# A change to a kernel

A Trainium2 kernel in raw Bass. Each change is traced through the code before it is run; then its result is given, and at the end why.

## The inputs

From the reference program:

~~~python
D_MODEL = 1024
BATCH = 1
SEQ = 1024
DEPTH = 1
DEC_BATCH = 8
DEC_SEQ = 16
PAST_LEN = 1024
CHUNK = 64
Q_BLOCK = 128
HGRN_DK = 128
HGRN_DV = 128
HGRN_HEADS = D_MODEL // HGRN_DK
DIFF_DH = 64
DIFF_HEADS = D_MODEL // (2 * DIFF_DH)
DIFF_SCALE = DIFF_DH ** -0.5
MEM_LEN = 256
MEM_HEADS = 4
MEM_DH = D_MODEL // MEM_HEADS
REL_BUCKETS = 32
REL_MAX_DIST = 128
D_FF = 256 * ((8 * D_MODEL // 3 + 255) // 256)
FFN_CONV = 3
N_BRANCH = 3
BRANCH_W = D_MODEL
RMS_EPS = 1e-6
IN_WIDTHS = (HGRN_HEADS * HGRN_DK, HGRN_HEADS * HGRN_DK, HGRN_HEADS * HGRN_DV, HGRN_HEADS * HGRN_DV,
             DIFF_HEADS * 2 * DIFF_DH, DIFF_HEADS * 2 * DIFF_DH, DIFF_HEADS * 2 * DIFF_DH,
             MEM_HEADS * MEM_DH, N_BRANCH * D_MODEL)
IN_COLS = sum(IN_WIDTHS)
kernel_name = "hybrid_stream_hgrn2_diffattn_step"
_drawn_inputs = setup_inputs
def setup_inputs(seed: int = 0) -> dict:
    key = jax.random.key(seed)
    ks = jax.random.split(key, 32)
    def nrm(k, shape, scale):
        return scale * jax.random.normal(k, shape, jnp.float32)
    return {
        "x_prompt": nrm(ks[0], (BATCH, SEQ, D_MODEL), 1.0),
        "x_sample": nrm(ks[1], (DEC_BATCH, DEC_SEQ, D_MODEL), 1.0),
        "mem_prompt": nrm(ks[2], (BATCH, MEM_LEN, D_MODEL), 1.0),
        "cache_diff_k": nrm(ks[3], (DEPTH, DEC_BATCH, DIFF_HEADS, PAST_LEN, 2 * DIFF_DH), 1.0),
        "cache_diff_v": nrm(ks[4], (DEPTH, DEC_BATCH, DIFF_HEADS, PAST_LEN, 2 * DIFF_DH), 1.0),
        "cache_mem_k": nrm(ks[5], (DEPTH, DEC_BATCH, MEM_HEADS, MEM_LEN, MEM_DH), 1.0),
        "cache_mem_v": nrm(ks[6], (DEPTH, DEC_BATCH, MEM_HEADS, MEM_LEN, MEM_DH), 1.0),
        "state_hgrn": nrm(ks[7], (DEPTH, DEC_BATCH, HGRN_HEADS, HGRN_DK, HGRN_DV), 0.5),
        "state_ffn_conv": nrm(ks[8], (DEPTH, DEC_BATCH, FFN_CONV - 1, 2 * D_FF), 1.0),
        "rel_bias": nrm(ks[9], (REL_BUCKETS, DIFF_HEADS), 0.5),
        "hgrn_lb_logits": nrm(ks[10], (DEPTH + 1, HGRN_HEADS * HGRN_DK), 1.0),
        "norm_attn": 1.0 + nrm(ks[11], (DEPTH, D_MODEL), 0.05),
        "w_in": nrm(ks[12], (DEPTH, D_MODEL, IN_COLS), D_MODEL ** -0.5),
        "hgrn_onorm": 1.0 + nrm(ks[13], (DEPTH, HGRN_DV), 0.05),
        "diff_lambda": nrm(ks[14], (DEPTH, 4, DIFF_DH), 0.1),
        "diff_subln": 1.0 + nrm(ks[15], (DEPTH, 2 * DIFF_DH), 0.05),
        "mem_norm": 1.0 + nrm(ks[16], (DEPTH, D_MODEL), 0.05),
        "w_mem_kv": nrm(ks[17], (DEPTH, D_MODEL, 2 * MEM_HEADS * MEM_DH), D_MODEL ** -0.5),
        "w_branch": nrm(ks[18], (DEPTH, N_BRANCH, BRANCH_W, D_MODEL), BRANCH_W ** -0.5),
        "w_out": nrm(ks[19], (DEPTH, D_MODEL, D_MODEL), D_MODEL ** -0.5),
        "norm_ffn": 1.0 + nrm(ks[20], (DEPTH, D_MODEL), 0.05),
        "w_up": nrm(ks[21], (DEPTH, D_MODEL, 2 * D_FF), D_MODEL ** -0.5),
        "conv_w": nrm(ks[22], (DEPTH, FFN_CONV, 2 * D_FF), FFN_CONV ** -0.5),
        "conv_b": nrm(ks[23], (DEPTH, 2 * D_FF), 0.02),
        "w_down": nrm(ks[24], (DEPTH, D_FF, D_MODEL), D_FF ** -0.5),
        "norm_final": 1.0 + nrm(ks[25], (D_MODEL,), 0.05),
    }
def setup_inputs(seed=0):
    import zlib
    import numpy as np
    out = dict(_drawn_inputs(seed))
    spreads = {}
    factors = {'hgrn_onorm': 3.449, 'conv_b': 4.292, 'diff_subln': 3.769, 'cache_mem_k': 2.784}
    for name, (base, spread) in spreads.items():
        noise = np.random.default_rng([zlib.crc32(name.encode()), seed]).standard_normal(out[name].shape)
        drawn = base * np.exp(spread * noise) if base else spread * noise
        out[name] = jnp.asarray(drawn.astype(out[name].dtype))
    for name, factor in factors.items():
        out[name] = (out[name] * factor).astype(out[name].dtype)
    return out
~~~

## The kernel

This version passes the check below. Parts that the changes do not touch are left out, as marked.

~~~python
import math
from contextlib import ExitStack
import concourse.bass as bass
from concourse import mybir
F32 = mybir.dt.float32
F32R = mybir.dt.float32r
U32 = mybir.dt.uint32
ALU = mybir.AluOpType
ACT = mybir.ActivationFunctionType
AX = mybir.AxisListType
ds = bass.ds
P = 128
D = 1024
KT = D // P
SEQ, DEC_B, DEC_S, PAST = 1024, 8, 16, 1024
ROWS = SEQ + DEC_B * DEC_S
NT = ROWS // P
PT = SEQ // P
NC, CW = 3, ROWS // 3
# ... lines 20 to 22 left out
DFF = 2816
FT = DFF // P
# ... lines 25 to 34 left out
class Count:
    def __init__(self, eng, sem):
        self.eng, self.sem, self.base, self.k, self.i, self.per = eng, sem, 0, 0, 0, 0
# ... lines 38 to 45 left out
    def done(self, ins):
        self.k += 1
        ins.then_inc(self.sem, 1)
        self.eng.wait_ge(self.sem, self.i * self.per + (self.base + self.k))
class Program:
# ... lines 51 to 62 left out
    def early_sem(self, name):
        self.early.append(self.nc.alloc_semaphore(name=name))
        return self.early[-1]
    def setup(self):
        nc = self.nc
        self.wst = self.sb("weight_stage", [P, 2, D])
        self.whi = self.sb("weight_hi", [P, 2, D], F32R)
        self.wlo = self.sb("weight_lo", [P, 2, D], F32R)
# ... lines 71 to 83 left out
    def load_w(self, sp, view, j, i=0, per=0):
# ... lines 85 to 88 left out
    def round_w(self, act, j, i=0, per=0):
        n = self.w + j
        act.wait_ge(self.w_dma[n % 2], i * (8 * per) + 16 * (n // 2 + 1))
        act.activation(self.whi[:, n % 2, :], self.wst[:, n % 2, :], ACT.Copy).then_inc(self.w_hi, 1)
    def rest_w(self, pool, j, i=0, per=0):
        n = self.w + j
        pool.wait_ge(self.w_hi, i * per + (n + 1))
        pool.tensor_tensor(self.wlo[:, n % 2, :], self.wst[:, n % 2, :], self.whi[:, n % 2, :].bitcast(F32),
                           ALU.subtract).then_inc(self.w_lo, 1)
    def w_parts(self, pe, j, i=0, per=0):
        n = self.w + j
        pe.wait_ge(self.w_lo, i * per + (n + 1))
        v = [t[:, n % 2, :].rearrange("p (k n) -> p k n", n=P) for t in (self.whi, self.wlo)]
        return v[0], v[1]
    def take(self, pe, k, i=0, per=0):
        r = self.r + k
        pe.wait_ge(self.free[r % 2], i * (per // 2) + (r // 2 + 1))
        return self.psum[r % 2]
    def ready(self, eng, k, i=0, per=0):
        r = self.r + k
        eng.wait_ge(self.full, i * per + (r + 1))
# ... lines 110 to 112 left out
    def gemm_t(self, pe, out, w, x, width=ROWS):
        (wh, wl), (xh, xl) = w, x
        n = width // NC if width == ROWS else width
        for k in range(KT):
            for c in range(width // n):
                cols = slice(c * n, (c + 1) * n)
                o = out[:, c, 0:n]
                pe.matmul(o, wh[:, k, :], xh[:, k, cols], start=(k == 0), stop=False)
                pe.matmul(o, wh[:, k, :], xl[:, k, cols], start=False, stop=False)
                last = pe.matmul(o, wl[:, k, :], xh[:, k, cols], start=False, stop=(k == KT - 1))
# ... lines 123 to 125 left out
    def gemm_piece(self, pe, out, w, x, c):
        (wh, wl), (xh, xl) = w, x
        cols = slice(c * CW, (c + 1) * CW)
        for k in range(KT):
            pe.matmul(out, wh[:, k, :], xh[:, k, cols], start=(k == 0), stop=False)
            pe.matmul(out, wh[:, k, :], xl[:, k, cols], start=False, stop=False)
            last = pe.matmul(out, wl[:, k, :], xh[:, k, cols], start=False, stop=(k == KT - 1))
        return last
    def gemm_rows(self, pe, out, w, x, nt=NT):
        (wh, wl), (xh, xl) = w, x
        for t in range(nt):
            rows = slice(t * P, (t + 1) * P)
            o = out[:, t // TPC, (t % TPC) * P:(t % TPC + 1) * P]
            for k in range(KT):
                pe.matmul(o, xh[:, k, rows], wh[:, k, :], start=(k == 0), stop=False)
                pe.matmul(o, xl[:, k, rows], wh[:, k, :], start=False, stop=False)
                last = pe.matmul(o, xh[:, k, rows], wl[:, k, :], start=False, stop=(k == KT - 1))
# ... lines 143 to 148 left out
    def w_in(self, block, i=0, per=0):
        w = self.x["w_in"][0].rearrange("(k p) n -> p k n", p=P)
# ... lines 151 to 153 left out
def norm_phase(g):
# ... lines 155 to 159 left out
    xr = g.sb("x_rows", [P, XT, D], ctx=ctx)
    sq = g.sb("x_squares", [P, D], ctx=ctx)
# ... lines 162 to 192 left out
    with nc.Block() as block:
        @block.sync
        def _(sp):
# ... lines 196 to 205 left out
            g.load_w(sp, g.w_in(W_HF), 0)
# ... lines 207 to 209 left out
            g.load_w(sp, g.w_in(W_HQ), 1)
# ... lines 211 to 216 left out
            g.load_w(sp, g.w_in(W_HI), 2)
            for t in range(NT, XT):
                load_x(t)
            g.load_w(sp, g.w_in(W_HG), 3)
            for t in range(NT, XT):
                sp.wait_ge(g.free[(g.r + t) % 2], (g.r + t) // 2 + 2)
                cols = slice((t - NT) * P, (t - NT + 1) * P)
                sp.dma_start(g.s["y_branch"][2].rearrange("k p n -> p k n")[:, :, cols], tmp[:, t % 2])\
# ... lines 225 to 274 left out
        def _(dve):
# ... lines 276 to 285 left out
            def rest(t):
                dve.wait_ge(h_hi, t + 1)
                cols = slice(t * P, (t + 1) * P)
                dve.tensor_tensor(g.hlo[:, :, cols], tmp[:, t % 2], g.hhi[:, :, cols].bitcast(F32), ALU.subtract)\
# ... lines 290 to 305 left out
            for n in range(2):
                dve.tensor_tensor(lbl[:, n, :], lbl[:, n, :], lbm[:], ALU.subtract).then_inc(lb_sub, 1)
# ... lines 308 to 323 left out
        def _(pool):
            pool.wait_ge(base_s, 3)
            for t in range(NT):
                pool.wait_ge(summed, t + 1)
                v = rs[:, t:t + 1]
                g.pool.done(pool.tensor_scalar(v, ss[:, t:t + 1], 1.0 / D, EPS, ALU.mult, ALU.add))
# ... lines 330 to 332 left out
            for t in range(NT, XT):
                pool.wait_ge(summed, t + 1)
                v = rs[:, t:t + 1]
                g.pool.done(pool.tensor_scalar(v, ss[:, t:t + 1], 1.0 / D, EPS, ALU.mult, ALU.add))
# ... lines 337 to 378 left out
class Results:
    def __init__(self, g, names):
        self.g, self.k, self.n, self.base = g, {n: k for k, n in enumerate(names)}, len(names), g.r
# ... lines 382 to 384 left out
    def take(self, pe, n, i=0):
        r = self.base + self.k[n]
        pe.wait_ge(self.g.free[r % 2], i * (self.n // 2) + (r // 2 + 1))
        return self.g.psum[r % 2]
    def ready(self, eng, n, i=0, ahead=0):
        eng.wait_ge(self.g.full, self.full_value(n, i, ahead))
# ... lines 391 to 396 left out
    def wait_freed(self, eng, n, i=0, back=0):
        eng.wait_ge(*self.freed_value(n, i, back))
def flat(ap):
    return ap.rearrange("p a n -> p (a n)")
def hgrn_phase(g):
# ... lines 402 to 430 left out
    near = [t[:, 0:D].rearrange("p (h n) -> p h n", h=4) for t in (gt0, gt1)]
    bn = vv[:, 0:D].rearrange("p (h n) -> p h n", h=HEADS)
# ... lines 433 to 436 left out
    NW = 6
# ... lines 438 to 453 left out
    with nc.Block() as block:
        @block.sync
        def _(sp):
# ... lines 457 to 476 left out
            def head(i, forget, query, values, after, last=False):
                g.load_w(sp, g.w_in(W_GL, i, 2), W_G0, i, NW)
# ... lines 479 to 484 left out
                g.load_w(sp, g.w_in(W_GL + 1, i, 2), W_G1, i, NW)
# ... lines 486 to 508 left out
            with sp.Fori(0, HEADS - 1) as i:
                head(i, *(g.w_in(n + 1, i, 1) for n in (W_HF, W_HQ, W_HI, W_HG)))
            head(HEADS - 1, g.w_in(W_DQ), g.w_in(W_DK), g.w_in(W_DV), g.w_in(W_DQ + 1), last=True)
# ... lines 512 to 595 left out
        def _(dve):
# ... lines 597 to 601 left out
            def difference(l, i, ahead=0):
# ... lines 603 to 608 left out
                dve.tensor_tensor(d, b, ref, ALU.subtract).then_inc(d_r, 1)
# ... lines 610 to 665 left out
            def head(i, last=False):
                for l in range(LEVELS):
# ... lines 668 to 670 left out
                    if l == 0:
                        for a, z, w in ((0, SEQ, P), (SEQ, ROWS, DEC_S)):
                            b, d = (t[:, a:z].rearrange("p (c n) -> p c n", n=w) for t in (bb, kd))
                            dve.tensor_tensor(d, b[:, :, w - 1:w].to_broadcast(list(b.shape)), b, ALU.subtract)\
# ... lines 675 to 764 left out
                def take(n):
                    ps = R.take(pe, n, i)
                    if n in riders:
                        p, c = riders[n]
                        w = g.w_parts(pe, p, i, NW)
                        return ps, g.gemm_piece(pe, ps[:, 3, 0:CW], w, (g.hhi, g.hlo), c)
                    return ps, None
# ... lines 772 to 865 left out
def diff_phase(g):
# ... lines 867 to 911 left out
    NW = 4
    first = 3
    before = Results(g, ["V"])
# ... lines 915 to 927 left out
    with nc.Block() as block:
        @block.sync
        def _(sp):
# ... lines 931 to 934 left out
            g.load_w(sp, g.w_in(W_DK + 1), 4)
# ... lines 936 to 942 left out
            def load_k(i, b):
# ... lines 944 to 948 left out
                blocks = kd[b, ds(i, 1)].rearrange("h (j r) d -> r (h j) d", r=32)
                for q in range(P // 32):
                    sp.dma_start(kbuf[slot][q * 32:(q + 1) * 32, :].rearrange("r (j c) -> r j c", c=32),
                                 blocks[:, :, q * 32:(q + 1) * 32]).then_inc(kc_in[slot], 16)
# ... lines 953 to 992 left out
            def vg(i):
                return g.w_in(W_DV + 1, i, 1), g.w_in(W_GL + 16, i, 1)
            def qk(i):
                return g.w_in(W_DQ + 2, i, 1), g.w_in(W_DK + 2, i, 1)
# ... lines 997 to 1000 left out
            head(HEADS - 2, vg(HEADS - 2) + (g.w_in(W_MQ), g.w_in(W_MQ + 1)))
            head(HEADS - 1, (g.w_in(W_MQ + 2), g.w_in(W_GL + 16 + HEADS - 1), g.w_in(W_MQ + 3), wk[0]), last=True)
# ... lines 1003 to 1120 left out
        def _(dve):
# ... lines 1122 to 1133 left out
            g.dve.done(dve.tensor_tensor(nlam[:], lsum[:, 1:2], lsum[:, 0:1], ALU.subtract))
# ... lines 1135 to 1211 left out
            dve.tensor_tensor(mlo, hmem, mhi.bitcast(F32), ALU.subtract).then_inc(mlo_r, 1)
# ... lines 1213 to 1247 left out
        def _(pe):
            def head(i):
                def take(n):
                    return R.take(pe, n, i)
                def ride(a, b):
                    for step in range(a, b):
                        piece, at = divmod(step, STEPS)
                        p, c = divmod(piece, NC)
                        if at == 0 or step == a:
                            wh, wl = g.w_parts(pe, first + p, i, NW)
# ... lines 1258 to 1260 left out
                        w, x = ((wh, g.hhi), (wh, g.hlo), (wl, g.hhi))[part]
# ... lines 1262 to 1369 left out
MEM_BLOCK = 32
def load_mem_k(g, sp, i, streams):
    for b in streams:
        blocks = g.x["cache_mem_k"][0, b, i:i + 1].rearrange("h (r j) (c n) -> r (h j c) n", r=MEM_BLOCK, c=2)
        for q in range(P // MEM_BLOCK):
            sp.dma_start(g.mem_kc[q * MEM_BLOCK:(q + 1) * MEM_BLOCK, b].rearrange("r c (j n) -> r (c j) n", n=MEM_BLOCK),
                         blocks[:, :, q * MEM_BLOCK:(q + 1) * MEM_BLOCK]).then_inc(g.mem_kc_in[b // 4], 16)
# ... lines 1377 to 1380 left out
def mem_phase(g):
# ... lines 1382 to 1407 left out
    W = {name: n for n, name in enumerate(
        ["Q3"] + [name for i in range(MH)
                  for name in [f"{what}{i}" for what in ("KA", "KB", "VA", "VB")] + [f"Q{q}" for q in made[i]]]
# ... lines 1411 to 1413 left out
    R = Results(g, ["Q3"] + [f"{n}{i}" for i, order in enumerate(orders) for n in order.split()])
# ... lines 1415 to 1421 left out
    with nc.Block() as block:
        @block.sync
        def _(sp):
            def wkv(v, n, i):
                w = g.x["w_mem_kv"][0].rearrange("(k p) n -> p k n", p=P)
                return w[:, :, ds(i * MD + (v * D + n * P), P)]
# ... lines 1428 to 1439 left out
            for i in range(MH):
                last = i == MH - 1
                views = [wkv(1, n ^ swapped[i], i) for n in range(2)]
                for n, name in enumerate(("VA", "VB")):
                    g.load_w(sp, views[n], W[f"{name}{i}"])
                following = [(g.w_in(W_MQ + q), W[f"Q{q}"]) for q in made[i]]
# ... lines 1446 to 1471 left out
        def _(act):
# ... lines 1473 to 1475 left out
            def sample_queries(i):
                for n, q in enumerate(queries[i % 2]):
# ... lines 1478 to 1484 left out
            def head(i):
# ... lines 1486 to 1560 left out
                if len(made[i]) > 1:
                    ps = ready("X")
                    for n, (q, c) in enumerate(pair):
# ... lines 1564 to 1577 left out
        def _(dve):
# ... lines 1579 to 1587 left out
            def y0_lo(k):
                dve.wait_ge(g.yhi_r, k + 1)
                dve.tensor_tensor(g.hlo[:, k, :], y0[k], g.hhi[:, k, :].bitcast(F32), ALU.subtract)\
                    .then_inc(g.ylo_r, 1)
            def head(i):
                last = i == MH - 1
                def sample_shift():
                    s = flat(R.ready(dve, f"SL{i}"))[:, 0:2 * MEM].rearrange("p (a n) -> p a n", n=MEM)
                    g.dve.done(dve.tensor_reduce(ms[:, 0:2], s, AX.X, ALU.max))
                    dve.tensor_tensor(s, s, ms[:, 0:2].unsqueeze(2).to_broadcast([P, 2, MEM]), ALU.subtract)\
# ... lines 1598 to 1634 left out
        def _(pe):
            pe.wait_ge(*g.mem_lo)
            def head(i):
                def query(ps, bank, q, c):
                    return g.gemm_piece(pe, ps[:, bank, 0:CW], g.w_parts(pe, W[f"Q{q}"]), (g.hhi, g.hlo), c)
                def take(n):
                    ps = R.take(pe, f"{n}{i}")
                    if n in riders[i]:
                        return ps, query(ps, 3, *riders[i][n])
                    return ps, None
# ... lines 1645 to 1652 left out
                def values(ps):
                    for name in ("VA", "VB"):
                        g.w_parts(pe, W[f"{name}{i}"])
                    wh, wl = (t[:].rearrange("p n (k c) -> p k n c", c=P) for t in (g.whi, g.wlo))
                    for t in range(MT):
                        rows_t = slice(t * P, (t + 1) * P)
                        o = ps[:, 2, t * MD:(t + 1) * MD].rearrange("p (n c) -> p n c", c=P)
                        for k in range(KT):
                            pe.matmul(o, mhi[:, k, rows_t], wh[:, k], start=(k == 0), stop=False)
                            pe.matmul(o, mlo[:, k, rows_t], wh[:, k], start=False, stop=False)
                            ins = pe.matmul(o, mhi[:, k, rows_t], wl[:, k], start=False, stop=(k == KT - 1))
# ... lines 1664 to 1741 left out
                if len(made[i]) > 1:
                    ps, _ = take("X")
                    for n, (q, c) in enumerate(pair):
# ... lines 1745 to 1755 left out
HR = ROWS // 2
# ... lines 1757 to 1769 left out
class Turn:
    def __init__(self, n0, i=0):
        self.n0, self.i = n0, i
    def wait(self, eng, sem, per, k):
        const = self.n0 * per + k
        if const > 0:
            eng.wait_ge(sem, self.i * (4 * per) + const)
    def pair(self, d, at=0):
        return ds(self.i * 4 + (self.n0 + d + at), 1)
def ffn_phase(g, mt, vec, gcol, room, off, at_end):
# ... lines 1780 to 1788 left out
    KH = KT // 2
    PART = KH * HR * 4
# ... lines 1791 to 1793 left out
    part_at = [off["x"] + n * PART for n in range(8)] + [off["y"] + n * PART for n in range(6)]
    quads = ("A12", "A11", "S1", "S2", "S4", "S3", "A22")
    X = {q: tuple(at(f"{q}_{what}", [P, KH, HR], F32R, part_at[2 * n + m]) for m, what in enumerate(("hi", "lo")))
         for n, q in enumerate(quads)}
    X["A21"] = tuple(at(f"A21_{what}", [P, KH, HR], F32R, part_at[10 + m]) for m, what in enumerate(("hi", "lo")))
    rs_row = at("x2_rstd", [P, ROWS], F32, part_at[6])
    rs = rs_row[:].rearrange("p (h n) -> p h n", h=2)
    mv = mt[:].rearrange("p k (h n) -> p k h n", h=2)
    class Bin:
        def __init__(self, start, size):
            self.next, self.end = start, start + size
        def take(self, name, shape, dt=F32):
            size = 4 * math.prod(shape[1:])
            t = at(name, shape, dt, self.next)
            self.next += -(-size // 32) * 32
            assert self.next <= self.end, name
            return t
    early = Bin(off["room"], room)
    gate0 = early.take("up_gate0", [P, EXT])
    value = early.take("up_value", [P, EXT])
    set1g, set1v = (early.take(n, [P, D]) for n in ("weight_stage_gate", "weight_stage_value"))
    t13, t2b, t4b = (at(n, [P, D // 2], F32, off["m"] + (2 * k + 1) * HR * 4)
                     for k, n in enumerate(("combination_1_3", "combination_2", "combination_4")))
    late = Bin(off["m"] + KH * ROWS * 4, KH * ROWS * 4)
# ... lines 1818 to 1822 left out
    S = {n: g.sem(n) for n in (
        "products_done", "operand_hi", "operand_lo", "combined_1", "combined_2", "combined_3", "combined_4",
# ... lines 1825 to 1828 left out
    prod, hi_r, lo_r = S["products_done"], S["operand_hi"], S["operand_lo"]
    pair_in = [[g.sem(f"{what}_weights{n}_in") for what in ("gate", "value")] for n in range(2)]
    ORDER = ("P1", "P5", "P6", "P3", "P7", "P2", "P4")
    def number(n, op):
        if (n, op) == (0, "P2"):
            return 4
        return 7 * n - 2 + ORDER.index(op) - (1 if n == FT - 1 and op == "P4" else 0)
    def wait_op(eng, sem, t, d, op):
        t.wait(eng, sem, 7, number(t.n0 + d, op) + 1 - 7 * t.n0)
    def slot(q):
        s = q % 4
        return tuple(w[:, s // 2, s % 2 * (D // 2):(s % 2 + 1) * (D // 2)] for w in (g.whi, g.wlo))
    def blocks(m):
        sg, sv = sets[m % 2]
        h = D // 2
        return {"B11": sg[:, 0:h], "B21": sg[:, h:D], "B12": sv[:, 0:h], "B22": sv[:, h:D],
                "T1": t13[:], "T3": t13[:], "T2": t2b[:], "T4": t4b[:]}
    SOURCE = {"P2": "B21", "P1": "B11", "P5": "T1", "P6": "T2", "P3": "B22", "P7": "T3", "P4": "T4"}
    COMBINED = {"P5": "combined_1", "P6": "combined_2", "P7": "combined_3", "P4": "combined_4"}
# ... lines 1848 to 1857 left out
        return acc[:, :, 0:256], acc[:, 1, 256:320].rearrange("p (b s) -> p b s", s=DEC_S)
    def column(t, d, half, j):
        return vec[:, t.pair(d, half * FT), :].rearrange("p a n -> p (a n)")[:, j:j + 1]
    def operand_hi(act, t, d, op):
        q = number(t.n0 + d, op)
        m = t.n0 + d + (op == "P2")
        if op in COMBINED:
            t.wait(act, S[COMBINED[op]], 1, d)
        else:
# ... lines 1867 to 1878 stand in the diff
        m = t.n0 + d
        cols = ds(t.i * (4 * P) + (half * DFF + m * P), P)
        sp.dma_start(sets[m % 2][half], w_views[:, :, cols]).then_inc(pair_in[m % 2][half], 16)
    def first_loads(sp):
        t = Turn(0)
        sp.wait_ge(g.w_lo, w_end)
        for d in range(2):
            load_pair(sp, t, d, 0)
            load_pair(sp, t, d, 1)
    def f_rows(t, d):
        return g.s["y_branch"].rearrange("n k p r -> (n k) p r")[t.pair(d)].rearrange("a p r -> p (a r)")
    def store_f(eng, t, d):
        t.wait(eng, S["gated_product"], 1, d + 1)
        eng.dma_start(f_rows(t, d)[:, 0:SEQ], cg[:, 0:SEQ]).then_inc(S["ffn_stored"], 16)
        eng.dma_start(f_rows(t, d)[:, SEQ:ROWS].rearrange("p (b s) -> p b s", s=DEC_S),
                      streams(cg)[:, :, 0:DEC_S]).then_inc(S["ffn_stored"], 16)
    def turns(eng, turn):
        for n in range(1, 2):
            turn(Turn(n), n)
        with eng.Fori(0, (FT - 6) // 4) as i:
# ... lines 1899 to 1902 left out
    ready_x = ((S["quadrant_lo"], 7 * KH),)
    class Down:
        pass
    dn = Down()
    dn.S = {n: g.sem(n) for n in (
        "down_step", "down_w_hi", "down_w_lo", "down_f_hi", "down_f_lo", "spare_full", "spare_free", "tile_full",
        "tile_out", "x3_squares", "x3_rstd", "y_ready", "x2_in", "x2_rows", "norm_final_in")}
    dn.new_out = [g.sem(f"new_rows{n}_out") for n in range(2)]
    dn.w_in = [g.sem(f"down_w{n}_in") for n in range(3)]
# ... lines 1912 to 1930 stand in the diff
    STEPS = 3 * FT
    TILE_SLOTS = ((3, 0, 1), (2, 3, 0), (1, 2, 3))
    SPARE_SLOT = (2, 1, 0)
    uses = [("x", 0), ("x", 1), ("x", 2)] + [("new", q) for q in range(6)] + [("x", n) for n in range(3, NT)]
    use_after = {}
    for u, (what, n) in enumerate(uses):
        if what == "x":
            use_after.setdefault(n // 3 * FT + (3, 6, 9)[n % 3], []).append(u)
        else:
            use_after.setdefault(11 + n, []).append(u)
    X_USE = {n: u for u, (what, n) in enumerate(uses) if what == "x"}
    TOTAL = 4 + 7 * (FT - 1)
    def load_step(sp, s):
# ... lines 1944 to 1956 stand in the diff
        else:
            sp.wait_ge(prod, TOTAL)
        sp.dma_start(dn.x2t[:], g.s["gates"][0:KT].rearrange("k p n -> p k n")[:, :, gi * RG:(gi + 1) * RG])\
            .then_inc(dn.S["x2_in"], 16)
    def store_y(sp, n):
        sp.wait_ge(dn.S["y_ready"], n + 1)
        out = g.o["y_prompt"][0, n * P:(n + 1) * P, :] if n < PT else g.o["y_sample"].rearrange("b s d -> (b s) d")
        sp.dma_start(out, dn.rows[:, n % 6, :]).then_inc(dn.y_out[n % 6], 16)
    def sync(sp):
        t = Turn(0)
        sp.wait_ge(lo_r, 4)
        load_pair(sp, t, 2, 0)
        load_pair(sp, t, 2, 1)
        def turn(t, n):
            if n <= FT - 3:
# ... lines 1972 to 1982 stand in the diff
            .then_inc(dn.S["norm_final_in"], 16)
        for s in range(3, STEPS):
            load_step(sp, s)
            gi, k = s // FT, s % FT
            if k == 6 and gi:
                for n in range(3 * gi - 3, 3 * gi):
                    store_y(sp, n)
            if k == 12 and gi < 2:
                load_x2(sp, gi + 1)
        for n in range(NT - 3, NT):
            store_y(sp, n)
        for n in range(6):
            sp.wait_ge(dn.y_out[n], 16 * len(range(n, NT, 6)))
        for n in range(2):
            sp.wait_ge(dn.new_out[n], 3 * 32)
    def down_hi(act, s):
# ... lines 1999 to 2007 stand in the diff
        gi = n // 3 if what == "x" else 0
        ps = bank[SPARE_SLOT[gi]]
        if what == "x":
            if n >= 6:
                act.wait_ge(dn.y_out[n % 6], 16 * (n // 6))
            act.activation(dn.rows[:, n % 6, :].rearrange("p (a n) -> p a n", a=2), ps, ACT.Copy)\
                .then_inc(dn.S["spare_free"], 1)
        else:
# ... lines 2016 to 2021 left out
            cols = slice(n * 8 * P, n * 8 * P + width)
            act.dma_start(g.o["conv_prompt"][0, 0][:, cols], dn.orow[0:PAD, n % 2, 0:width])\
                .then_inc(dn.new_out[n % 2], 16)
            act.dma_start(g.o["conv_sample"][0].rearrange("b j n -> (b j) n")[:, cols],
# ... lines 2026 to 2032 left out
    def scalar(act):
        t0 = Turn(0)
# ... lines 2035 to 2038 left out
        def m2(t, d):
            wait_op(act, prod, t, d - 1, "P2")
            t.wait(act, S["tap2_gate"], 1, d - 1)
            t.wait(act, S["new_gate"], 1, d - 1)
            copy_out(gates[(t.n0 + d) % 2], 0, acc(t.n0 + d - 1, "P2")).then_inc(S["m2_out"], 1)
        def m1(t):
            wait_op(act, prod, t, 0, "P1")
            copy_out(gates[t.n0 % 2], 1, acc(t.n0, "P1")).then_inc(S["m1_out"], 1)
# ... lines 2047 to 2050 left out
        def first_out(p):
            act.wait_ge(prod, p + 1)
# ... lines 2053 to 2094 left out
        pads(t0, 0, 0)
        pads(t0, 0, 1)
        quad_hi("A22", lambda j: mv[:, KH + j, 1], S["normed"], 2 * KH)
        first_out(0)
        quad_hi("A21", lambda j: mv[:, j, 1], S["normed"], 3 * KH)
        first_out(1)
        quad_hi("S1", lambda j: mv[:, j, 1], S["sum_1"], 0)
        first_out(2)
        operand_hi(act, t0, 0, "P2")
# ... lines 2104 to 2119 stand in the diff
            m1(t)
            news(t, -1, 0)
            operand_hi(act, t, 0, "P7")
            if n < FT - 1:
                operand_hi(act, t, 0, "P2")
            silu(t, -1)
            if n < FT - 1:
                pads(t, 1, 0)
            pads(t, 0, 1)
            operand_hi(act, t, 0, "P4")
            if n < FT - 1:
# ... lines 2131 to 2138 stand in the diff
                m2(t, 1)
                operand_hi(act, t, 1, "P6")
        turns(act, turn)
# ... lines 2142 to 2148 stand in the diff
            down_hi(act, s)
            gi, k = s // FT, s % FT
            if k == 2 and gi:
                for n in range(3 * gi - 3, 3 * gi):
                    squares(act, n)
            for u in use_after.get(s - 2, ()):
                spare_out(act, u)
        for n in range(NT - 3, NT):
            squares(act, n)
    def combine(dve, t, d, which):
        n = t.n0 + d
        b = blocks(n)
        def slot_free(op):
            if n > 1:
                wait_op(dve, lo_r, t, d - 1, op)
            else:
                dve.wait_ge(S["quadrant_lo"], 5 * KH)
        if which == 1:
# ... lines 2167 to 2169 left out
            dve.tensor_tensor(t13[:], b["B12"], b["B11"], ALU.subtract).then_inc(S["combined_1"], 1)
        elif which == 2:
            t.wait(dve, S["combined_1"], 1, d)
            slot_free("P6")
            dve.tensor_tensor(t2b[:], b["B22"], t13[:], ALU.subtract).then_inc(S["combined_2"], 1)
        elif which == 3:
            wait_op(dve, lo_r, t, d, "P5")
            t.wait(dve, S["combined_2"], 1, d)
            dve.tensor_tensor(t13[:], b["B22"], b["B12"], ALU.subtract).then_inc(S["combined_3"], 1)
        else:
            t.wait(dve, S["combined_2"], 1, d)
            slot_free("P4")
            dve.tensor_tensor(t4b[:], b["B21"], t2b[:], ALU.subtract).then_inc(S["combined_4"], 1)
# ... lines 2183 to 2185 left out
    def taps(dve, t, d, half):
        src, dst = (gates[(t.n0 + d) % 2], cg) if half == 0 else (value, cv)
        what = ("gate", "value")[half]
        for j in (1, 2):
            t.wait(dve, S[f"tap{j - 1}_{what}"], 1, d + 1)
            dve.scalar_tensor_tensor(dst[:, 0:CONV], src[:, j:j + CONV], column(t, d, half, NST + j),
                                     dst[:, 0:CONV], ALU.mult, ALU.add).then_inc(S[f"tap{j}_{what}"], 1)
# ... lines 2193 to 2202 left out
    def c11(dve, t):
        gate = gates[t.n0 % 2]
        t.wait(dve, S["m1_out"], 1, 0)
        add_out(dve, "c11_out", gate, 0, held(gate, 0), acc_parts(acc(t.n0, "P1")))
    def u2_u4(dve, t):
        gate = gates[t.n0 % 2]
        wait_op(dve, prod, t, 0, "P6")
        add_out(dve, "u2_out", gate, 1, held(gate, 1), acc_parts(acc(t.n0, "P6")))
        t.wait(dve, S["u2_out"], 1, 0)
        t.wait(dve, S["new_value"], 1, 0)
        add_out(dve, "u4_out", value, 0, held(gate, 1), acc_parts(acc(t.n0, "P5")))
    def c22_u3_c12(dve, t):
        gate = gates[t.n0 % 2]
        wait_op(dve, prod, t, 0, "P7")
        t.wait(dve, S["u4_out"], 1, 0)
        add_out(dve, "c22_out", value, 1, held(value, 0), acc_parts(acc(t.n0, "P7")))
        add_out(dve, "u3_out", gate, 1, held(gate, 1), acc_parts(acc(t.n0, "P7")))
        add_out(dve, "c12_out", value, 0, held(value, 0), acc_parts(acc(t.n0, "P3")))
    def c21(dve, t, d):
        gate = gates[(t.n0 + d) % 2]
        wait_op(dve, prod, t, d, "P4")
        t.wait(dve, S["u3_out"], 1, d)
# ... lines 2225 to 2231 stand in the diff
            dve.wait_ge(dn.S["down_step"], FT * (n // 3 + 1))
        else:
            dve.wait_ge(dn.S["tile_full"], n // 3 * 2 + n % 3 + 1)
        dve.wait_ge(dn.S["spare_free"], X_USE[n] + 1)
        x = dn.rows[:, n % 6, :].rearrange("p (a n) -> p a n", a=2)
        dve.tensor_tensor(x, x, bank[TILE_SLOTS[n // 3][n % 3]], ALU.add).then_inc(dn.S["tile_out"], 1)
    def y_rows(dve, n):
        dve.wait_ge(dn.S["x3_rstd"], n + 1)
        x = dn.rows[:, n % 6, :]
        dve.scalar_tensor_tensor(x, x, dn.rs[:, n:n + 1], dn.grow[:], ALU.mult, ALU.mult)\
            .then_inc(dn.S["y_ready"], 1)
    def vector(dve):
        t0 = Turn(0)
# ... lines 2245 to 2247 left out
        def quad_lo(q, j, src, hi_at):
            dve.wait_ge(S["quadrant_hi"], hi_at + j + 1)
            dve.tensor_tensor(X[q][1][:, j, :], src, X[q][0][:, j, :].bitcast(F32), ALU.subtract)\
# ... lines 2251 to 2254 left out
        for n, (quad, k, h) in enumerate(order):
            if n + 1 < len(order):
                normed(*order[n + 1][1:])
            quad_lo(quad, n % KH, mv[:, k, h], n // KH * KH)
        for j in range(KH):
            dve.wait_ge(S["normed"], 3 * KH + j + 1)
            dve.wait_ge(S["quadrant_lo"], KH + j + 1)
            dve.tensor_tensor(mv[:, j, 0], mv[:, j, 0], mv[:, j, 1], ALU.subtract).then_inc(S["sum_3"], 1)
        for j in range(KH):
            dve.wait_ge(S["quadrant_lo"], 3 * KH + j + 1)
            dve.tensor_tensor(mv[:, j, 1], mv[:, j, 1], mv[:, KH + j, 1], ALU.add).then_inc(S["sum_1"], 1)
        for j in range(KH):
# ... lines 2267 to 2283 stand in the diff
        taps(dve, t0, 0, 1)
        combine(dve, t0, 1, 4)
        combine(dve, t0, 1, 3)
        def turn(t, n):
            if n > 1:
                c21(dve, t, -1)
            c11(dve, t)
            taps(dve, t, -1, 0)
            if n < FT - 1:
                combine(dve, t, 1, 1)
                combine(dve, t, 1, 2)
            u2_u4(dve, t)
            product(dve, t, -1)
            if n < FT - 1:
# ... lines 2298 to 2305 stand in the diff
        turns(dve, turn)
# ... lines 2307 to 2313 stand in the diff
            gi, k = s // FT, s % FT
            if k == 2 and gi:
                for n in range(3 * gi - 3, 3 * gi):
                    tile_out(dve, n)
            down_f_lo(dve, s)
            if k == 4 and gi:
                for n in range(3 * gi - 3, 3 * gi):
                    y_rows(dve, n)
        tile_out(dve, NT - 3)
        tile_out(dve, NT - 2)
        y_rows(dve, NT - 3)
        tile_out(dve, NT - 1)
        y_rows(dve, NT - 2)
        y_rows(dve, NT - 1)
    def gpsimd(pool):
# ... lines 2329 to 2345 stand in the diff
            if n < FT - 1:
                operand_lo(pool, t, 0, "P2")
            operand_lo(pool, t, 0, "P4")
            if n < FT - 1:
                operand_lo(pool, t, 1, "P1")
# ... lines 2351 to 2360 stand in the diff
            if k == 2 and gi:
                for n in range(3 * gi - 3, 3 * gi):
                    rstd(n)
        for n in range(NT - 3, NT):
            rstd(n)
    def first_parts_act(act):
        for q, name in enumerate(PLAIN):
            act.wait_ge(pair_in[0][q // 2], 16)
            act.activation(slot(q)[0], blocks(0)[name], ACT.Copy).then_inc(hi_r, 1)
    def first_parts_pool(pool):
        for q, name in enumerate(PLAIN):
            pool.wait_ge(hi_r, q + 1)
            hi, lo = slot(q)
            pool.tensor_tensor(lo, blocks(0)[name], hi.bitcast(F32), ALU.subtract).then_inc(lo_r, 1)
    def tensor(pe):
        t0 = Turn(0)
        def steps(out, q, quad, first, last_one, arriving=None, at=0):
            wh, wl = (w.rearrange("p (k n) -> p k n", n=P) for w in slot(q))
            xh, xl = X[quad]
            for k in range(KH):
                if arriving is not None:
                    pe.wait_ge(arriving, at + k + 1)
                for b, (c, n) in enumerate(CHUNKS):
                    o, cols = out[:, b, 0:n], slice(c, c + n)
                    pe.matmul(o, wh[:, k, :], xh[:, k, cols], start=(k == 0 and first), stop=False)
                    pe.matmul(o, wh[:, k, :], xl[:, k, cols], start=False, stop=False)
                    last = pe.matmul(o, wl[:, k, :], xh[:, k, cols], start=False, stop=(k == KH - 1 and last_one))
            return last
        def plain(p, quads, arriving=(None, None), at=(0, 0)):
            q = p % 2 * 2
            pe.wait_ge(lo_r, q + 1)
            steps(bank[p], q, quads[0], True, False, arriving[0], at[0])
            pe.wait_ge(lo_r, q + 2)
            steps(bank[p], q + 1, quads[1], False, True, arriving[1], at[1]).then_inc(prod, 1)
        def run(t, op, quad, arriving=None, at=0):
            wait_op(pe, lo_r, t, 0, op)
            q = number(t.n0, op)
            steps(bank[q % 4], q, quad, True, True, arriving, at).then_inc(prod, 1)
        def turn(t, n):
# ... lines 2400 to 2403 left out
            run(t, "P1", "A11")
# ... lines 2405 to 2407 left out
            run(t, "P5", "S1", arriving, 4 * KH)
# ... lines 2409 to 2412 left out
            run(t, "P6", "S2", arriving, 5 * KH)
# ... lines 2414 to 2420 left out
            if n < FT - 1:
                run(t, "P2", "A12")
# ... lines 2423 to 2431 left out
        run(t0, "P2", "A12")
        turns(pe, turn)
        def spare(u):
            what, n = uses[u]
            gi = n // 3 if what == "x" else 0
# ... lines 2437 to 2441 left out
            if what == "x":
# ... lines 2443 to 2455 left out
        for s in range(STEPS):
            gi, k = s // FT, s % FT
            pe.wait_ge(dn.S["down_w_lo"], s + 1)
            pe.wait_ge(dn.S["down_f_lo"], s + 1)
            for m in range(3):
                if k == 0:
                    if gi == 0:
                        pe.wait_ge(*((S["u2_out"], FT - 1), (S["c12_out"], FT - 1), (S["u3_out"], FT - 1))[m])
                    elif m == 0:
                        pe.wait_ge(dn.S["spare_free"], X_USE[3 * gi] if gi == 1 else X_USE[3 * gi - 1] + 1)
# ... lines 2466 to 2475 stand in the diff
                if k == FT - 1 and m < 2:
                    last.then_inc(dn.S["tile_full"], 1)
            last.then_inc(dn.S["down_step"], 1)
            for u in use_after.get(s, ()):
                spare(u)
    return {"rs": rs_row[:], "first_loads": first_loads, "first_pads": first_pads, "first_parts_act": first_parts_act,
            "first_parts_pool": first_parts_pool, "sync": sync, "scalar": scalar, "vector": vector,
            "gpsimd": gpsimd, "tensor": tensor}
def merge_phase(g, ahi, alo, mt, vec, yst, gt, pd, gcol, room, off):
# ... lines 2485 to 2492 left out
    NW, LOOPS, NB = 2, 4, 3
# ... lines 2494 to 2523 left out
    def wait_used(eng, n, k):
        if k < KT - 1:
            eng.wait_ge(k_used, n * (KT - 1) + (k + 1))
        else:
            eng.wait_ge(g.full, r0 + 8 * (n + 1))
    with nc.Block() as block:
        @block.sync
        def _(sp):
# ... lines 2532 to 2535 left out
            def load_x(i, c):
                cols = ds(i * (2 * P) + c * P, P)
                sp.dma_start(xc[:, c, 0:PT, :], g.x["x_prompt"][0].rearrange("(t p) d -> p t d", p=P)[:, :, cols])\
                    .then_inc(x_in[c], 16)
                sp.dma_start(xc[:, c, PT, :], g.x["x_sample"].rearrange("b s d -> (b s) d")[:, cols])\
# ... lines 2541 to 2578 left out
            for v, ts in enumerate(vec_tiles):
                cols, n = slice(ts.start * P, ts.stop * P), len(ts) * P
                for lo, hi, src in ((0, NST, g.x["state_ffn_conv"][0].rearrange("b j n -> (b j) n")),
                                    (NST, NST + 3, g.x["conv_w"][0]), (NST + 3, NV, g.x["conv_b"])):
                    sp.dma_start(VB[v][lo:hi, 0:n], src[:, cols]).then_inc(vec_in, 16)
# ... lines 2584 to 2588 left out
        def _(act):
            def hi(n, k):
# ... lines 2591 to 2600 left out
            for n in range(NB):
# ... lines 2602 to 2608 left out
                for k in range(KT - 1):
                    hi(n + 1, k) if n < NB - 1 else merged_hi(k)
                R.ready(act, "B", LOOPS - 1)
                g.round_w(act, 3, LOOPS - 1, NW)
                hi(n + 1, KT - 1) if n < NB - 1 else merged_hi(KT - 1)
# ... lines 2614 to 2631 left out
            for v, ts in enumerate(vec_tiles[:EARLY]):
# ... lines 2633 to 2637 left out
            post.freed(act.activation(tiles(rs), ps[:, 0:NC, 0:CW], ACT.Ln, bias=g.eps[:], scale=P / D), "MS")
# ... lines 2639 to 2642 left out
        def _(dve):
            def lo(n, k):
                dve.wait_ge(yhi_r, n * KT + (k + 1))
                dve.tensor_tensor(alo[:, k, :], yst[:, k, :], ahi[:, k, :].bitcast(F32), ALU.subtract)\
                    .then_inc(ylo_r, 1)
            def merged_lo(k):
                dve.wait_ge(mhi_r, k + 1)
                for dst, part, hi in zip(in_halves(alo[:, k, :]), in_order(mt[:, k, :]),
                                         in_halves(ahi[:, k, :].bitcast(F32))):
                    last = dve.tensor_tensor(dst, part, hi, ALU.subtract)
# ... lines 2653 to 2657 left out
            for n in range(NB):
# ... lines 2659 to 2675 left out
                for k in range(KT - 1):
                    lo(n + 1, k) if n < NB - 1 else merged_lo(k)
                product(LOOPS - 1, 1)
                lo(n + 1, KT - 1) if n < NB - 1 else merged_lo(KT - 1)
# ... lines 2680 to 2716 left out
        def _(pe):
            even_banks = [(n * CW, CW) for n in range(NC)]
            halved_banks = [(h * HR + c, n) for h in range(2) for c, n in CHUNKS]
            def product(ps, w, arriving=None, at=0, leaving=False, open_sum=True, banks=even_banks):
                wh, wl = w
                for k in range(KT):
                    if arriving is not None:
                        pe.wait_ge(arriving, at + k + 1)
                    for n, (c, width) in enumerate(banks):
                        cols = slice(c, c + width)
                        o = ps[:, n, 0:width]
                        pe.matmul(o, wh[:, k, :], ahi[:, k, cols], start=(k == 0 and open_sum), stop=False)
                        pe.matmul(o, wh[:, k, :], alo[:, k, cols], start=False, stop=False)
                        last = pe.matmul(o, wl[:, k, :], ahi[:, k, cols], start=False, stop=(k == KT - 1))
# ... lines 2731 to 2799 left out
_OUTS = [("y_prompt", (1, SEQ, D)), ("y_sample", (DEC_B, DEC_S, D)),
# ... lines 2801 to 2807 left out
def shape_constants():
# ... lines 2809 to 2812 left out
    for l in range(LEVELS):
        h = 1 << l
        m.append((s // (2 * h) == t // (2 * h)) & (s // h % 2 == 0) & (t // h % 2 == 1))
# ... lines 2816 to 2869 left out
~~~

## The check

Each version is built for the chip and then run in the instruction-level simulator with its race detector on. The run must end, and the outputs must be finite and agree with the reference within bounds. A version can fail by a data race, a semaphore race, a deadlock, NaN or inf, wrong values, a read of memory that it has not written, or a refusal by the build. The simulator fills memory that was never written with NaN and refuses most reads of bytes that still belong to an earlier tile.

## Change 1, to the kernel above

~~~diff
--- before.py
+++ after.py
@@ -1867,12 +1867,12 @@
             act.wait_ge(pair_in[m % 2][op == "P3"], t.i * 32 + 16 * (m // 2 + 1))
         t.wait(act, prod, 7, {4: 3, 5: 3, 6: 4}.get(q, q - 3) - 7 * t.n0)
         act.activation(slot(q)[0], blocks(m)[SOURCE[op]], ACT.Copy).then_inc(hi_r, 1)
-    def operand_lo(pool, t, d, op):
+    def operand_lo(eng, t, d, op):
         q = number(t.n0 + d, op)
         m = t.n0 + d + (op == "P2")
-        wait_op(pool, hi_r, t, d, op)
+        wait_op(eng, hi_r, t, d, op)
         hi, lo = slot(q)
-        pool.tensor_tensor(lo, blocks(m)[SOURCE[op]], hi.bitcast(F32), ALU.subtract).then_inc(lo_r, 1)
+        eng.tensor_tensor(lo, blocks(m)[SOURCE[op]], hi.bitcast(F32), ALU.subtract).then_inc(lo_r, 1)
     PLAIN = ("B21", "B11", "B22", "B12")
     w_views = g.x["w_up"][0].rearrange("(k p) n -> p k n", p=P)
     def load_pair(sp, t, d, half):
@@ -1912,19 +1912,21 @@
     dn.f_in = [g.sem(f"down_f{n}_in") for n in range(4)]
     dn.y_out = [g.sem(f"y_rows{n}_out") for n in range(6)]
     RG = 3 * P
-    dn.a = Bin(part_at[0], 6 * PART)
-    dn.w = dn.a.take("down_w", [P, 3, D])
-    dn.whi = dn.a.take("down_w_hi_part", [P, 3, D], F32R)
-    dn.wlo = dn.a.take("down_w_lo_part", [P, 3, D], F32R)
-    dn.f = dn.a.take("down_f", [P, 4, RG])
-    dn.fhi = dn.a.take("down_f_hi_part", [P, 4, RG], F32R)
-    dn.flo = dn.a.take("down_f_lo_part", [P, 4, RG], F32R)
+    dn.w, dn.whi, dn.wlo, dn.f, dn.fhi, dn.flo = ([] for _ in range(6))
+    spill = Bin(part_at[6], PART)
+    for n in range(4):
+        home = Bin(part_at[2 * n], 2 * PART) if n < 3 else spill
+        if n < 3:
+            for list_, what, dt in ((dn.w, "w", F32), (dn.whi, "w_hi_part", F32R), (dn.wlo, "w_lo_part", F32R)):
+                list_.append(home.take(f"down_{what}{n}", [P, D], dt))
+        for list_, what, dt in ((dn.f, "f", F32), (dn.fhi, "f_hi_part", F32R), (dn.flo, "f_lo_part", F32R)):
+            list_.append(home.take(f"down_{what}{n}", [P, RG], dt))
     dn.b = Bin(part_at[8], 6 * PART)
     dn.x2t = dn.b.take("x2_columns", [P, KT, RG])
     dn.rows = dn.b.take("x3_rows", [P, 6, D])
     dn.grow = dn.b.take("norm_final_row", [P, D])
     dn.sq = dn.b.take("x3_square", [P, 2, D])
-    dn.c = Bin(part_at[6], 2 * PART)
+    dn.c = Bin(part_at[7], PART)
     dn.orow = dn.c.take("new_conv_rows", [P, 2, D])
     dn.ss = dn.c.take("x3_sum", [P, NT])
     dn.rs = dn.c.take("x3_rstd_col", [P, NT])
@@ -1944,13 +1946,13 @@
         k, gi = s % FT, s // FT
         if s >= 3:
             sp.wait_ge(dn.S["down_w_lo"], s - 2)
-        sp.dma_start(dn.w[:, s % 3, :], g.x["w_down"][0][k * P:(k + 1) * P, :]).then_inc(dn.w_in[s % 3], 16)
+        sp.dma_start(dn.w[s % 3][:], g.x["w_down"][0][k * P:(k + 1) * P, :]).then_inc(dn.w_in[s % 3], 16)
         if s >= 4:
             sp.wait_ge(dn.S["down_f_lo"], s - 3)
         if gi == 0:
             sp.wait_ge(S["ffn_stored"], 32 * (k + 1))
         f = g.s["y_branch"].rearrange("n k p r -> (n k) p r")[k][:, gi * RG:(gi + 1) * RG]
-        sp.dma_start(dn.f[:, s % 4, :], f).then_inc(dn.f_in[s % 4], 16)
+        sp.dma_start(dn.f[s % 4][:], f).then_inc(dn.f_in[s % 4], 16)
     def load_x2(sp, gi):
         if gi:
             sp.wait_ge(dn.S["spare_full"], X_USE[3 * gi - 1] + 1)
@@ -1972,11 +1974,14 @@
                 wait_op(sp, lo_r, t, 0, "P4")
                 load_pair(sp, t, 2, 0)
                 load_pair(sp, t, 2, 1)
-            store_f(sp, t, -1)
+            if n < FT - 1:
+                store_f(sp, t, -1)
             if n == FT - 1:
-                wait_op(sp, prod, t, 0, "P5")
-                for s in range(3):
+                for s, op in enumerate(("P1", "P5")):
                     load_step(sp, s)
+                    wait_op(sp, prod, t, 0, op)
+                load_step(sp, 2)
+                store_f(sp, t, -1)
         turns(sp, turn)
         load_x2(sp, 0)
         sp.dma_start(dn.grow[:], g.x["norm_final"].unsqueeze(0).to_broadcast([P, D]))\
@@ -1999,9 +2004,9 @@
         act.wait_ge(dn.w_in[s % 3], 16 * (s // 3 + 1))
         if s >= 3:
             act.wait_ge(dn.S["down_step"], s - 2)
-        act.activation(dn.whi[:, s % 3, :], dn.w[:, s % 3, :], ACT.Copy).then_inc(dn.S["down_w_hi"], 1)
+        act.activation(dn.whi[s % 3][:], dn.w[s % 3][:], ACT.Copy).then_inc(dn.S["down_w_hi"], 1)
         act.wait_ge(dn.f_in[s % 4], 16 * (s // 4 + 1))
-        act.activation(dn.fhi[:, s % 4, :], dn.f[:, s % 4, :], ACT.Copy).then_inc(dn.S["down_f_hi"], 1)
+        act.activation(dn.fhi[s % 4][:], dn.f[s % 4][:], ACT.Copy).then_inc(dn.S["down_f_hi"], 1)
     def spare_out(act, u):
         what, n = uses[u]
         act.wait_ge(dn.S["spare_full"], u + 1)
@@ -2104,16 +2109,16 @@
         operand_hi(act, t0, 1, "P1")
         quad_hi("S2", lambda j: mv[:, KH + j, 1], S["sum_2"], 0)
         first_out(3)
+        operand_hi(act, t0, 1, "P5")
         quad_hi("S4", lambda j: mv[:, KH + j, 0], S["sum_4"], 0)
         quad_hi("S3", lambda j: mv[:, j, 0], S["sum_3"], 0)
-        operand_hi(act, t0, 1, "P5")
         for sem, v in ready_x:
             act.wait_ge(sem, v)
         pads(t0, 1, 0)
+        m2(t0, 1)
+        operand_hi(act, t0, 1, "P6")
         tap0(t0, 0, 1)
         news(t0, 0, 1)
-        m2(t0, 1)
-        operand_hi(act, t0, 1, "P6")
         def turn(t, n):
             operand_hi(act, t, 0, "P3")
             tap0(t, -1, 0)
@@ -2131,8 +2136,8 @@
                 operand_hi(act, t, 1, "P1")
                 operand_hi(act, t, 1, "P5")
             else:
-                down_hi(act, 0)
-                down_hi(act, 1)
+                for s in range(3):
+                    down_hi(act, s)
             tap0(t, 0, 1)
             news(t, 0, 1)
             if n < FT - 1:
@@ -2142,7 +2147,6 @@
         t = Turn(FT)
         tap0(t, -1, 0)
         news(t, -1, 0)
-        down_hi(act, 2)
         silu(t, -1)
         store_f(act, t, -1)
         for s in range(3, STEPS):
@@ -2225,7 +2229,7 @@
         add_out(dve, "c21_out", gate, 1, held(gate, 1), acc_parts(acc(t.n0 + d, "P4")))
     def down_f_lo(dve, s):
         dve.wait_ge(dn.S["down_f_hi"], s + 1)
-        dve.tensor_tensor(dn.flo[:, s % 4, :], dn.f[:, s % 4, :], dn.fhi[:, s % 4, :].bitcast(F32), ALU.subtract)\
+        dve.tensor_tensor(dn.flo[s % 4][:], dn.f[s % 4][:], dn.fhi[s % 4][:].bitcast(F32), ALU.subtract)\
             .then_inc(dn.S["down_f_lo"], 1)
     def tile_out(dve, n):
         if n % 3 == 2:
@@ -2267,17 +2271,22 @@
             dve.wait_ge(S["sum_3"], j + 1)
             dve.tensor_tensor(mv[:, KH + j, 1], mv[:, KH + j, 1], mv[:, j, 0], ALU.subtract).then_inc(S["sum_2"], 1)
             quad_lo("S1", j, mv[:, j, 1], 4 * KH)
+        operand_lo(dve, t0, 0, "P2")
         combine(dve, t0, 1, 1)
+        operand_lo(dve, t0, 1, "P1")
         for j in range(KH):
             dve.wait_ge(S["sum_2"], j + 1)
             dve.tensor_tensor(mv[:, KH + j, 0], mv[:, KH + j, 0], mv[:, KH + j, 1], ALU.subtract)\
                 .then_inc(S["sum_4"], 1)
             quad_lo("S2", j, mv[:, KH + j, 1], 5 * KH)
+            if j == 1:
+                operand_lo(dve, t0, 1, "P5")
         combine(dve, t0, 1, 2)
         for j in range(KH):
             quad_lo("S4", j, mv[:, KH + j, 0], 6 * KH)
         for j in range(KH):
             quad_lo("S3", j, mv[:, j, 0], 7 * KH)
+        operand_lo(dve, t0, 1, "P6")
         for sem, v in ready_x:
             dve.wait_ge(sem, v)
         dve.memset(gate1[:, 0:PAD], 0.0).then_inc(S["pads_zeroed"], 1)
@@ -2298,8 +2307,8 @@
                 combine(dve, t, 1, 4)
             c22_u3_c12(dve, t)
             if n == FT - 1:
-                down_f_lo(dve, 0)
-                down_f_lo(dve, 1)
+                for s in range(3):
+                    down_f_lo(dve, s)
             else:
                 combine(dve, t, 1, 3)
             taps(dve, t, 0, 1)
@@ -2307,7 +2316,6 @@
         t = Turn(FT)
         c21(dve, t, -1)
         taps(dve, t, -1, 0)
-        down_f_lo(dve, 2)
         product(dve, t, -1)
         dve.wait_ge(dn.S["norm_final_in"], 16)
         for s in range(3, STEPS):
@@ -2329,17 +2337,14 @@
         t0 = Turn(0)
         def down_w_lo(s):
             pool.wait_ge(dn.S["down_w_hi"], s + 1)
-            pool.tensor_tensor(dn.wlo[:, s % 3, :], dn.w[:, s % 3, :], dn.whi[:, s % 3, :].bitcast(F32),
+            pool.tensor_tensor(dn.wlo[s % 3][:], dn.w[s % 3][:], dn.whi[s % 3][:].bitcast(F32),
                                ALU.subtract).then_inc(dn.S["down_w_lo"], 1)
         def rstd(n):
             pool.wait_ge(dn.S["x3_squares"], n + 1)
             v = dn.rs[:, n:n + 1]
             g.pool.done(pool.tensor_scalar(v, dn.ss[:, n:n + 1], 1.0 / D, EPS, ALU.mult, ALU.add))
             pool.tensor_tensor(v, v, g.mhalf[:], ALU.pow).then_inc(dn.S["x3_rstd"], 1)
-        operand_lo(pool, t0, 0, "P2")
-        operand_lo(pool, t0, 1, "P1")
-        operand_lo(pool, t0, 1, "P5")
-        operand_lo(pool, t0, 1, "P6")
+        pool.wait_ge(lo_r, 8)
         def turn(t, n):
             operand_lo(pool, t, 0, "P3")
             operand_lo(pool, t, 0, "P7")
@@ -2351,10 +2356,9 @@
                 operand_lo(pool, t, 1, "P5")
                 operand_lo(pool, t, 1, "P6")
             else:
-                down_w_lo(0)
-                down_w_lo(1)
+                for s in range(3):
+                    down_w_lo(s)
         turns(pool, turn)
-        down_w_lo(2)
         for s in range(3, STEPS):
             down_w_lo(s)
             gi, k = s // FT, s % FT
@@ -2466,10 +2470,10 @@
                     else:
                         pe.wait_ge(dn.S["tile_out"], 3 * gi - 3 + m)
                 acc = bank[TILE_SLOTS[gi][m]]
-                fh, fl = (f[:, s % 4, m * P:(m + 1) * P] for f in (dn.fhi, dn.flo))
+                fh, fl = (f[s % 4][:, m * P:(m + 1) * P] for f in (dn.fhi, dn.flo))
                 for h in range(2):
                     cols = slice(h * 512, (h + 1) * 512)
-                    wh, wl = dn.whi[:, s % 3, cols], dn.wlo[:, s % 3, cols]
+                    wh, wl = dn.whi[s % 3][:, cols], dn.wlo[s % 3][:, cols]
                     pe.matmul(acc[:, h, :], fh, wh, start=(k == 0), stop=False)
                     pe.matmul(acc[:, h, :], fl, wh, start=False, stop=False)
                     last = pe.matmul(acc[:, h, :], fh, wl, start=False, stop=(k == FT - 1))
~~~

### Trace

1. Hunks, in the diff's order.
 - `operand_lo`: takes any engine; writes the lo half of `slot(q)`, waits `hi_r`, increments `lo_r`.
 - `dn.*` layout: one block at `part_at[0]` becomes per-slot tiles in parts 0-1, 2-3, 4-5, with f slot 3 in part 6; `dn.c` shrinks to part 7.
 - `load_step`: tile lists instead of an index.
 - `sync` turn FT-1: new order of loads, `prod` waits and `store_f`.
 - `down_hi`, `down_f_lo`, `down_w_lo`, PE: list indexing; step 2 moves into turn FT-1.
 - `scalar` prologue: P5 and P6 `operand_hi`, and `m2`, move earlier.
 - `vector` prologue: four `operand_lo` calls arrive; `gpsimd` loses them and waits `lo_r` 8.

2. Space. HR = 576, KH = 4, so PART = 4·576·4 = 9216 bytes. Each home n < 3 takes 3·4096 + 3·1536 = 16896 of 18432. The spill takes 4608 of 9216. `dn.c` takes 8192 + 64 + 64 = 8320 of 9216. Every `assert` in `Bin.take` holds. Each tile is [P, D] or [P, RG], so the DMA, ACT, DVE, Pool and PE slices match the old shapes.

3. `slot(q)` lo written by DVE for q = 4..7. Numbers: (0,P2) = 4, (1,P1) = 5, (1,P5) = 6, (1,P6) = 7. Can DVE raise `lo_r` before Pool's first four? `operand_lo` q = 4 waits `hi_r` 5; ACT's fifth hi follows `prod` ≥ 3; product 1 (p = 1) waited `lo_r` 4 through `plain`. All four Pool increments therefore precede. The same `prod` waits (3, 3, 4, and 7-3 = 4) free slots 0 to 3 after `plain`. Pool then waits `lo_r` 8 before its P3, so the increments stay in one order. The operands are SBUF with a single dtype view, which DVE already subtracts elsewhere. Closed.

4. Could the prologue lock up? DVE's P2 and P1 lo need ACT's hi after S1; S1's hi needs `sum_1`, issued earlier on DVE. P5's lo at j = 1 needs ACT past `quad_hi("S2")`, which needs `sum_2` 4, complete in the previous DVE loop, and `first_out(3)`, which needs `prod` 4. P5's hi also needs `combined_1`, issued earlier on DVE. P6's hi needs `combined_2` and `prod` 4, and ACT reaches it after `ready_x` (`quadrant_lo` 28), with all the `quad_lo` loops ahead of DVE's P6 lo. `m2(t0, 1)` has constants 0 for `tap2_gate` and `new_gate`, so `Turn.wait` emits no wait; it needs `prod` 5, fed by q = 4's lo.

5. One thing stays open there: `pads(t0, 1, 0)` precedes P6's hi on ACT, while DVE's `memset(gate1...)` with `pads_zeroed` follows P6's lo. The body of `pads` is left out, so whether it waits on `pads_zeroed` is unknown. No finding rests on it.

6. The new homes against the quadrants they overwrite. `quads` gives A12 parts 0, 1; A11 parts 2, 3; S1 parts 4, 5; S2 parts 6, 7. So step 0 overwrites A12, step 1 A11, step 2 S1, and f of step 3 part of S2. Who reads them last? FT = 22. `number(n, op)` = 7n-2+index. Turn 20: P1 138, P5 139, P6 140, P3 141, P7 142, P2 143, P4 144. Turn 21: P1 145, P5 146, P6 147, P3 148, P7 149, P4 150. On PE, `run(t, "P2", "A12")` runs under `if n < FT - 1`, so A12 is last read by product 143 in turn 20, and completion shows as `prod` ≥ 144.

7. Steps 1 and 2 in sync turn 21: the loop runs `load_step(sp, 0)`, then waits P1 (`prod` 146), `load_step(sp, 1)`, waits P5 (`prod` 147), then `load_step(sp, 2)`. A11's last reader, P1 of turn 21, is done before step 1's DMA, and S1's last reader, P5, before step 2's. Both close. Step 3's f goes into S2 and follows `load_x2(sp, 0)`, which with gi = 0 takes the `else` branch: `sp.wait_ge(prod, TOTAL)`, TOTAL = 4 + 147 = 151. Closed.

8. Step 0: what orders its DMA behind product 143? `load_step(0)` with s = 0 skips `if s >= 3` and goes straight to `sp.dma_start(dn.w[s % 3][:], ...)`. The removed line `wait_op(sp, prod, t, 0, "P5")` stood in front of it, and the removed unconditional `store_f` too. The nearest earlier waits on sync: turn 19 waits `lo_r` for P4 of turn 19; turn 20 has `n <= FT - 3` false and only `store_f(sp, t, -1)`, which waits `gated_product` at 20·1 + 0 = 20.

9. Does `gated_product` 20 imply `prod` 144 indirectly? It is raised by `product(dve, t, -1)` in DVE turn 20. Before it DVE does `c21` (P4 of turn 19), `c11`, `taps`, `combine` 1 and 2, and `u2_u4`, which waits `prod` for P6: number 140, so `prod` ≥ 141. `c22_u3_c12`, which waits P7, comes after `product`. Through ACT, `silu(t, -1)` follows `operand_hi(act, t, 0, "P2")`, q = 143, waiting `prod` ≥ 140. `combine(t, 1, 2)` waits `lo_r` for P6 only. The first waits of `combine` 1 and the body of `product` are left out; their inputs are weight blocks and piece 19's gate and value, none made by product 143. The strongest printed bound is `prod` ≥ 141, with P3 (141), P7 (142) and P2 (143) still open.

10. Is the overlap of bytes real? `dn.w[0]` covers bytes 0..4095 of part 0. A12 hi fills part 0 at 2304 bytes per k, so k = 0 and the larger part of k = 1 are overwritten. P2 of turn 20 reads `xh[:, k, cols]` for k = 0..3 from there. The f DMA of step 0 starts at byte 12288, in part 1, which is A12 lo; its only added wait is `ffn_stored` 32, met long ago. The DMA is a separate agent from PE; the Trainium skill says engines run independently and only semaphores order them, and that unsynchronized access to the same memory is a hazard. So both DMAs are unordered against those matmul reads. In time, PE still has two products before P2 while sync needs only the end of `product` and one store issue, so the writes can land before or during the read.

11. Remaining places. ACT's `down_hi` and Pool's `down_w_lo` for steps 0..2 wait `w_in`, `down_w_hi`; step 2's load follows `prod` P5, so the engines' writes are covered there. `store_f` for piece 20 now follows `load_step(2)`, whose `ffn_stored` wait is 96, met by earlier stores; P5 of turn 21 does not need piece 20's store in the printed lines, so no cycle shows.

12. Weighing: the unordered write of step 0's weights into A12 rests on printed lines and has no closing wait on any schedule. The `pads` question is unseen. The forecast is a data race between the sync DMA into `dn.w[0]` and the P2 matmuls of turn 20.

Verdict before the run: it fails with a data race (chance of passing: 10 in 100).

### Result

The version failed with a data race.

~~~text
RaceCondition: Single-core race (core 0)
WRITE(down_w0_7289) without proper synchronization with prior op READ(A12_hi_7261) which is PE instruction #16066, but this WRITE is only synchronized with PE instructions through #16015. The current op is SDMA packets on HWDGE queue of SP (qSPDynamicHW) engines 0,1,2,3,4,5,6,7,8,9,10,11,12,13,14,15 (#1029 on engine 0).
Prior Instruction I-14986 :  PE Matmult out=[dt.float32@group1_set+1024:[[2048, 128], [1, 256]]] in=[dt.float32r@A12_hi_7261_set:[[2304, 128], [1, 256]], dt.float32r@weight_lo_set+1536:[[2048, 128], [1, 128]]] start_tensor_calc=False stop_tensor_calc=False tile_size=(128, 128) tile_position=(0, 0) 
Current Instruction I-7795 :  SP DMACopy out=[dt.float32@down_w0_7289_set:[[1024, 128], [1, 1024]]] in=[dt.float32@in_w_down_set:[[1024, 128], [1, 1024]]] queue=qSPDynamicHW mode=Copy oob_is_err=True cce_op=AluOpType.bypass single_packet=False ant_dge_precooked=True  update:S[down_w0_in]+=16
~~~

## Trying a fix

Steps 8 to 10 found this fault. The WRITE is step 0's DMA into `down_w0`; the READ, PE #16066, is a P2 matmul on `A12_hi`. Its `weight_lo+1536` is the slot of product 143. The sync queue must wait for `prod` 144 before `load_step(sp, 0)`.

~~~diff
--- before.py
+++ after.py
@@ -1978,4 +1978,5 @@
                 store_f(sp, t, -1)
             if n == FT - 1:
+                wait_op(sp, prod, t, -1, "P2")
                 for s, op in enumerate(("P1", "P5")):
                     load_step(sp, s)
~~~

For turn 21, `number(20, "P2") + 1` is 144, so both step 0 DMAs follow the last reads of A12, and the engine writes follow the DMAs. Steps 1 and 2 keep their waits for P1 and P5. P2 of turn 20 needs weights that sync loaded in turn 19, so the new wait closes no cycle. The remaining risk is a later fault in left-out lines, such as the order around the delayed store of piece 20. Chance of passing: 88 in 100.

The patched version passed the check.

The run confirms that the wait for `prod` 144 ends the race and that no other fault shows in the simulator; the patched version was not run on a chip. It cures the fault with exactly the order needed: step 0's two DMAs give up only their overlap with products up to P2 of turn 20, and may still run beside P4 of turn 20 and the products of turn 21.

## Why change 1 failed

The rule that decides the case is that only semaphores order independent agents on shared memory; it is in the Trainium skill's overview. Before the change, the P5 wait of turn 21 (`prod` 147) and `store_f` stood in front of `load_step(sp, 0)`, which does not wait on `prod` itself. A chip could be harmed too, since the DMA may replace operands not yet read.

The trace in hindsight. Steps 8 and 9 decided it: no `prod` wait before step 0, and a strongest bound of 141. The message's instruction gap of 51 = 24 + 24 + 3 fits that bound, on the likely count of 24 matmuls per product. Step 9 left the body of `product` open, and step 5 the body of `pads`. The patched version keeps the same prologue, so in the simulator the order that step 5 left open does not deadlock. It likewise keeps the prologue of steps 3 and 4, which raised no report.

To carry over. When a buffer is moved onto bytes that other work still reads, or the DMA that fills it is issued earlier, find the last reader of each old operand and check that some wait before the DMA on its issuing queue implies that this reader has completed. Here that means `prod` at the product's number plus one, waited for directly or implied by another semaphore.
